# A change to a kernel

A Trainium2 kernel in raw Bass. Each change is traced through the code before it is run; then its result is given, and at the end why.

## The inputs

From the reference program:

~~~python
D_MODEL = 1024
BATCH = 1
SEQ = 512
DEPTH = 2
GLA_HEADS = 4
GLA_DK = 64
GLA_DV = 128
GLA_GATE_RANK = 16
GLA_GATE_TEMP = 16.0
GLA_CHUNK = 64
NSA_HEADS = 8
NSA_KV_GROUPS = 2
NSA_HPG = NSA_HEADS // NSA_KV_GROUPS
NSA_DH = 64
NSA_CMP_BLOCK = 32
NSA_CMP_STRIDE = 16
NSA_CMP_HIDDEN = 128
NSA_SEL_BLOCK = 64
NSA_TOPN = 16
NSA_WINDOW = 512
NSA_QBLOCK = 128
NSA_BRANCHES = 3
SGU_WIDTH = 2 * D_MODEL
SGU_GROUPS = 8
SGU_CHUNK = 128
FFN_HIDDEN = 4 * D_MODEL
NORM_EPS = 1e-6
NEG_BIG = -1e30
POS_BIG = 1e30
EVEN_PROJ_SIZES = (GLA_HEADS * GLA_DK, GLA_HEADS * GLA_DK, GLA_HEADS * GLA_DV, GLA_GATE_RANK, GLA_HEADS * GLA_DV, NSA_HEADS * NSA_DH, NSA_KV_GROUPS * NSA_DH, NSA_KV_GROUPS * NSA_DH, NSA_KV_GROUPS * NSA_DH, NSA_KV_GROUPS * NSA_DH, NSA_KV_GROUPS * NSA_DH, NSA_KV_GROUPS * NSA_DH, NSA_HEADS * NSA_BRANCHES)
EVEN_PROJ_WIDTH = sum(EVEN_PROJ_SIZES)
EVEN_MIX_WIDTH = GLA_HEADS * GLA_DV + NSA_HEADS * NSA_DH
DEPTH_2 = 1
GRID_W = 64
HEAD_DIM = 64
def setup_inputs(seed=0):
    out = dict(first_inputs(seed))
    for name, value in second_inputs(seed + 1).items():
        if name != "x":
            out[name + "_2"] = value
    return out
def setup_inputs(seed=0):
    import zlib
    import numpy as np
    out = dict(_drawn_inputs(seed))
    spreads = {}
    factors = {'nsa_gate_b': 4.689,
     'o_ln_g': 3.8,
     'o_ln_b': 22.564,
     'ln0_b_2': 2.8,
     'b_in_2': 8.0,
     'na_rpb_2': 42.814,
     'swa_sink_2': 64.0,
     'b_out_2': 3.355,
     'ln1_b_2': 2.782,
     'b_ff1_2': 6.871,
     'b_ff2_2': 3.332,
     'ln2_b_2': 2.795}
    for name, (base, spread) in spreads.items():
        noise = np.random.default_rng([zlib.crc32(name.encode()), seed]).standard_normal(out[name].shape)
        drawn = base * np.exp(spread * noise) if base else spread * noise
        out[name] = jnp.asarray(drawn.astype(out[name].dtype))
    for name, factor in factors.items():
        out[name] = (out[name] * factor).astype(out[name].dtype)
    return out
~~~

## The kernel

This version passes the check below. Parts that the changes do not touch are left out, as marked.

~~~python
from contextlib import ExitStack
import numpy as np
import concourse.bass as bass
from concourse import mybir
F32 = mybir.dt.float32
F32R = mybir.dt.float32r
BF16 = mybir.dt.bfloat16
ACT = mybir.ActivationFunctionType
ALU = mybir.AluOpType
AX = mybir.AxisListType
P = 128
T = 512
TB = T // P
D = 1024
KC = D // P
FF = 4 * D
RING = 4
AHEAD = 3
NEG = -1e30
# ... lines 20 to 29 stand in the diff
for _name, _n in STAGES:
    BASE[_name] = NP
# ... lines 32 to 38 left out
CON, NC = {}, 0
# ... lines 40 to 43 left out
ITEM, NI = {}, 0
for _name, _n in [("prep0", 8), ("gla", 4), ("nsa", 4), ("sgu", 16), ("ln0", 8), ("na", 4), ("swa", 4), ("mixed", 8), ("ln1", 8)]:
    ITEM[_name] = NI
    NI += _n
UNITS = []
# ... lines 49 to 53 left out
U_NA = len(UNITS)
# ... lines 55 to 68 left out
def panel_reader(n):
    for name, first, count in [(s, BASE[s], c) for s, c in STAGES]:
        if first <= n < first + count:
            i = n - first
            if name.startswith("ffn"):
                return "act" if i % 16 < 8 else "dve"
            if name == "sgu_in":
# ... lines 76 to 82 stand in the diff
    _r = panel_reader(_n)
    for _e in READS:
        READS[_e].append(READS[_e][-1] + (_r == _e))
# ... lines 86 to 93 stand in the diff
        sems = {}
        def sem(name):
            if name not in sems:
                sems[name] = ctx.enter_context(nc.semaphore(name))
            return sems[name]
        place = [16512]
# ... lines 100 to 107 left out
        raw = keep("raw", [P, RING, KC * P])
        ring = keep("ring", [P, RING, 2, KC * P], F32R)
# ... lines 110 to 115 stand in the diff
        vecs = keep("vecs", [P, NV])
        cons = keep("cons", [P, NC])
# ... lines 118 to 120 left out
        stat = keep("stat", [P, 16, 16])
# ... lines 122 to 124 left out
        def at(name, shape, kb, dt=F32):
            assert shared + int(kb * 1024) + int(np.prod(shape[1:])) * 4 <= nc.sbuf_usable_end, name
            return nc.alloc_sbuf_tensor_at(name, shape, dt, offset=shared + int(kb * 1024))
        xb = at("xb", [P, KC, 2, T], 0, F32R)
        acc = at("acc", [P, KC, T], 32)
# ... lines 130 to 140 left out
        g_r = at("g_r", [P, 4, T], 64)
        n_q = at("n_q", [P, 4, T], 16)
# ... lines 143 to 153 stand in the diff
        c_w2 = at("c_w2", [P, 2, HD], 78.75)
        c_pos = at("c_pos", [P, 2, CMP_BLOCK], 79.25)
        g_wg = at("g_wg", [16, 2 * P], 80)
        n_gate = at("n_gate", [P, TB, 24], 79.5)
        n_p = at("n_p", [P, 2, T], 48)
        n_pt = at("n_pt", [P, 2, T], 52)
        n_o = at("n_o", [P, TB, 8, HD], 56)
# ... lines 161 to 181 left out
        ps = [ctx.enter_context(nc.psum_tensor(f"ps{i}", [P, T], F32)) for i in range(8)]
        ident = cons[:, CON["ident"]:CON["ident"] + P]
# ... lines 184 to 189 left out
        hi_done, lo_done = sem("hi_done"), sem("lo_done")
        panel_done = sem("panel_done")
        taken = {"act": sem("act_taken"), "dve": sem("dve_taken")}
        setup = sem("setup")
        def act_split(act, n, more=0, panels_more=0):
            m = n + AHEAD
            if m >= NP:
                return
            act.wait_ge(landed[m % RING], 16 * (m // RING + 1) + more)
            if m >= RING:
                act.wait_ge(panel_done, m - RING + 1 + panels_more)
            nc.scalar.activation(ring[:, m % RING, 0], raw[:, m % RING], ACT.Copy).then_inc(hi_done, 1)
        def dve_split(dve, n, more=0):
            m = n + AHEAD
            if m >= NP:
                return
            dve.wait_ge(hi_done, m + 1 + more)
# ... lines 207 to 216 stand in the diff
                pe_free(pe, n, free_more)
            pe.wait_ge(lo_done, n + 1 + more)
            bank = ps[BANK[n]] if bank is None else bank
            blocks = list(blocks)
            for i, k in enumerate(blocks):
                if ready is not None:
                    pe.wait_ge(ready[0], ready[1] + k + 1)
                for w, xx in ((0, 0), (0, 1), (1, 0)):
                    mm = nc.tensor.matmul(bank[:, :], ring[:, n % RING, w, k * P:(k + 1) * P], operand[:, k, xx],
                                          start=(i == 0 and w == 0 and xx == 0),
                                          stop=(i == len(blocks) - 1 and w == 1))
            if last:
                mm.then_inc(panel_done, 1)
# ... lines 230 to 237 left out
            act.wait_ge(sem("xf_ready"), i + 1)
# ... lines 239 to 241 left out
            nc.gpsimd.tensor_tensor(dst[:, 1], src, dst[:, 0].bitcast(F32), ALU.subtract).then_inc(sem("xlo_ready"), 1)
        def xf_free(dve, i):
            if i >= 4:
                dve.wait_ge(sem("xlo_ready"), i - 3)
        def item_ready(name):
            return (sem("xlo_ready"), ITEM[name])
        def act_square(act, i, k, src):
            if 8 * i + k >= 2:
                act.wait_ge(sem("sq_summed"), 8 * i + k - 1)
            nc.scalar.activation(sq[:, k % 2], src, ACT.Square).then_inc(sem("sq_ready"), 1)
        def act_squares(act, i, src, wait=None):
# ... lines 253 to 257 left out
        def act_sd(act, i, eps, src=None):
# ... lines 259 to 268 left out
        def pe_square(pe, i, k):
            pe.wait_ge(sem("sq_ready"), 8 * i + k + 1)
            pe_sum(pe, sq[:, k % 2], k).then_inc(sem("sq_summed"), 1)
# ... lines 272 to 282 left out
            mm.then_inc(sem("spread"), 1)
# ... lines 284 to 287 left out
            dve.wait_ge(sem("spread"), SPREAD[name] + 1)
# ... lines 289 to 301 left out
            dve.wait_ge(sem("spread"), SPREAD[name] + 1)
# ... lines 303 to 308 left out
                    .then_inc(sem("xf_ready"), 1)
# ... lines 310 to 347 left out
        def act_items(act, name, dst, src, n=KC, first=0):
            for k in range(n):
                act_item(act, ITEM[name] + k, dst[:, first + k], src(ITEM[name] + k))
        def pool_items(pool, name, dst, src, n=KC, first=0):
# ... lines 352 to 367 left out
        def dve_ln(dve, chain, m, name, g, src=h):
# ... lines 369 to 371 left out
            dve.wait_ge(sem("spread"), SPREAD[f"mean{m}"] + 1)
# ... lines 373 to 382 left out
                                               op0=ALU.mult, op1=ALU.mult).then_inc(sem("xf_ready"), 1)
# ... lines 384 to 386 left out
                act.wait_ge(sem("xf_ready"), i + 1)
# ... lines 388 to 513 left out
                pe.wait_ge(sem("at_out"), u_)
# ... lines 515 to 530 left out
        def pe_attention(pe, first, last, probs, turned, beside=None):
            for i in range(first, last + 2):
                if i < last:
                    pe_scores(pe, i)
                if beside is not None:
                    beside(i - first)
                if first <= i - 1 < last:
                    pe_turn(pe, i - 1, probs)
                if i - 2 >= first:
                    pe_values(pe, i - 2, turned)
        NMAX, SUM, SINK, DEN, REC, WGT = range(6)
        def act_attention(act, first, last, probs, turned, beside=None):
            for i in range(first, last + 2):
                if i < last:
                    kind, g, p, t, k0, nk, head = UNITS[i]
                    s = i % 4
                    act.wait_ge(sem("at_max"), i + 1)
                    if i >= 2:
                        act.wait_ge(sem("at_turn"), i - 1)
                    src = a_s[:, i % 2, 0:nk] if kind == "na" else ps[4 + i % 2][:, 0:nk]
                    nc.scalar.activation(probs[:, i % 2, 0:nk], src, ACT.Exp, bias=stat[:, NMAX, s:s + 1],
                                         accum_out=stat[:, SUM, s:s + 1]).then_inc(sem("at_probs"), 1)
                    if kind == "swa":
                        nc.scalar.activation(stat[:, SINK, s:s + 1], col("sink", head), ACT.Exp,
                                             bias=stat[:, NMAX, s:s + 1]).then_inc(sem("at_sink"), 1)
                if first <= i - 1 < last:
                    nk = UNITS[i - 1][5]
                    act.wait_ge(sem("at_turn"), i)
                    if i >= 3:
                        act.wait_ge(sem("at_values"), i - 2)
                    nc.scalar.activation(turned[:, (i - 1) % 2, 0:nk], ps[6 + (i - 1) % 2][:, 0:nk], ACT.Copy)\
                        .then_inc(sem("at_turned"), 1)
                if beside is not None:
                    beside(i - first)
        def dve_attention(dve, chain, first, last, o, beside=None):
            for i in range(first, last + 2):
# ... lines 567 to 587 left out
                if i - 2 >= first:
                    w = i - 2
                    kind, g, p, t, k0, nk, head = UNITS[w]
                    s = w % 4
                    dve.wait_ge(sem("at_values"), w + 1)
                    den = stat[:, SUM, s:s + 1]
                    if kind == "swa":
                        dve.wait_ge(sem("at_sink"), w - U_SWA + 1)
                        chain(nc.vector.tensor_tensor(stat[:, DEN, s:s + 1], den, stat[:, SINK, s:s + 1], ALU.add))
                        den = stat[:, DEN, s:s + 1]
                    chain(nc.vector.reciprocal(stat[:, REC, s:s + 1], den))
                    res = ps[2][:, 0:HD]
                    dst = o[:, t, head]
# ... lines 601 to 608 stand in the diff
                        nc.vector.tensor_scalar(dst, res, stat[:, REC, s:s + 1], None, ALU.mult)\
                            .then_inc(sem("at_out"), 1)
                if beside is not None:
                    beside(i - first)
        def pe_outs(pe, o, count, wait):
            pe.wait_ge(*wait)
            for k in range(4):
                i = count + k
                if i >= 2:
                    pe.wait_ge(sem("xf_out"), i - 1)
                for t in range(TB):
                    mm = nc.tensor.transpose(ps[4 + i % 2][:, t * P:(t + 1) * P], o[:, t, k * P:(k + 1) * P], ident)
                mm.then_inc(sem("outs_turned"), 1)
        def dve_outs(dve, name, count, scale=None):
            for k in range(4):
                i = ITEM[name] + k
                xf_free(dve, i)
                dve.wait_ge(sem("outs_turned"), count + k + 1)
                bank = ps[4 + (count + k) % 2][:, :]
                if scale is None:
                    ins = nc.vector.tensor_copy(xf[:, i % 4], bank)
# ... lines 630 to 632 left out
                ins.then_inc(sem("xf_ready"), 1)
                dve.wait_ge(sem("xf_ready"), i + 1)
                dve.sem_inc(sem("xf_out"), 1)
# ... lines 636 to 650 left out
                pe.wait_ge(sem("v_done"), v - 1)
# ... lines 652 to 658 left out
                .then_inc(sem("v_done"), 1)
        M0, M2 = BASE["mix0_in"], BASE["mix2_in"]
        block = ctx.enter_context(nc.Block())
        @block.sync
        def _(sp):
# ... lines 664 to 669 left out
            def turn(first):
                for s in range(RING):
                    sp.wait_ge(lo_done, first + s - RING + 1)
# ... lines 673 to 676 left out
            for n in range(NP // RING * RING, NP):
                sp.wait_ge(lo_done, n - RING + 1)
                sp.dma_start(raw[:, n % RING], stream[n]).then_inc(landed[n % RING], 16)
# ... lines 680 to 682 left out
            sp.wait_ge(sem("stored"), 16 * KC)
        @block.gpsimd
# ... lines 685 to 708 stand in the diff
            pool.memset(acc[:, :, :], 0.0).then_inc(sem("acc_zero"), 1)
            pool_residual(pool, 1)
            pool.wait_ge(sem("h_ready"), 2 * KC)
            pool.dma_start(gb[:, :, :], ln_gb).then_inc(sem("sgu_in"), 16)
            pool.dma_start(wst[:, :, :], w_s).then_inc(sem("wst_in"), 16)
            pool.dma_start(bs[:, :], b_s).then_inc(sem("sgu_in"), 16)
# ... lines 715 to 717 left out
            for t in range(TB):
                pool.wait_ge(sem("vn_ready"), t + 1)
                if t == 0:
                    pool.wait_ge(sem("sgu_in"), 32)
# ... lines 722 to 758 left out
        def _(pe):
# ... lines 760 to 775 left out
                pe.wait_ge(sem("v_done"), 4)
# ... lines 777 to 799 left out
                        pe.wait_ge(sem("gla_out_taken"), 2 * (t - 2) + odd + 1)
# ... lines 801 to 812 left out
            for i in range(23):
# ... lines 814 to 825 left out
                        gla_increment(c)
# ... lines 827 to 888 stand in the diff
            pe_spread(pe, "post1")
            B = BASE["sgu_in"]
# ... lines 891 to 898 left out
            pe_pair(pe, B, (sem("pre_lo"), KC), lambda k: pe_square(pe, 4, k))
# ... lines 900 to 931 left out
                             (sem("xlo_ready"), ITEM["sgu"] + KC * half) if k == 0 else None)
# ... lines 933 to 936 left out
            pe_ffn(pe, "ffn1", (sem("pre_lo"), 2 * KC), lambda k: pe_square(pe, 6, k), norm=7)
# ... lines 938 to 948 left out
            pe.wait_ge(sem("v_done"), 10)
# ... lines 950 to 965 left out
            pe_outs(pe, a_o[:, :, :, :].rearrange("p t h d -> p t (h d)"), 8, (sem("at_out"), U_SWA))
            pe.wait_ge(sem("xf_out"), 12)
            pe.wait_ge(sem("v_done"), 11)
# ... lines 969 to 973 left out
            pe_outs(pe, w_o[:, :, :, :].rearrange("p t h d -> p t (h d)"), 12, (sem("at_out"), NU))
# ... lines 975 to 994 left out
        def _(act):
# ... lines 996 to 1004 left out
            def copy_out(n, dst, func=ACT.Copy, **kw):
                act.wait_ge(panel_done, n + 1)
                return nc.scalar.activation(dst, ps[BANK[n]][:, :], func, **kw).then_inc(taken["act"], 1)
# ... lines 1008 to 1042 left out
                        .then_inc(sem("gla_out_taken"), 1)
            for i in range(23):
# ... lines 1045 to 1083 left out
                if i == 19:
                    act.wait_ge(sem("gla_ssq"), TB)
# ... lines 1086 to 1112 stand in the diff
            act_ffn(act, "ffn0", norm=3)
            act.wait_ge(sem("corrected"), 1)
# ... lines 1115 to 1118 left out
            for i in range(2 * KC):
                act_split(act, B + i)
                act.wait_ge(taken["dve"], READS["dve"][B + i + 1])
                if i >= 2:
                    act.wait_ge(sem("vt_turn"), i - 1)
                nc.scalar.activation(sq[:, i % 2], xf[:, 2 + i % 2], ACT.Gelu_apprx_tanh).then_inc(sem("v_gelu"), 1)
# ... lines 1125 to 1166 left out
            def beside(i, first, count, take):
                if i < NA_UNITS:
                    for b in blocks_beside(i, count, NA_UNITS):
                        if b % KC == 0:
                            act_split(act, first + b // KC)
                        if b % KC == KC - 1:
                            take(b // KC)
# ... lines 1174 to 1204 left out
                act.wait_ge(sem("xf_ready"), i + 1)
                nc.scalar.activation(h[:, k], tile(i), ACT.Identity, bias=col("ln2_b", k)).then_inc(sem("y_ready"), 1)
        @block.vector
        def _(dve):
# ... lines 1209 to 1257 left out
                dve.wait_ge(sem("gla_out_taken"), 2 * t + 2)
# ... lines 1259 to 1261 left out
            def gla_norm(t):
                v = g_o[:, t].rearrange("p (h d) -> p h d", h=4)
                nc.vector.tensor_tensor(v, v, stat[:, 4, 4 * t:4 * t + 4].unsqueeze(2).to_broadcast([P, 4, P]),
                                        ALU.mult).then_inc(sem("gla_o_ready"), 1)
            for i in range(23):
# ... lines 1267 to 1275 left out
                    for c in range(2 * (i - 12), min(2 * (i - 12) + 2, 2 * TB - 1)):
                        gla_step(c)
# ... lines 1278 to 1283 stand in the diff
                    for t in range(TB):
                        gla_norm(t)
# ... lines 1286 to 1350 stand in the diff
            dve.wait_ge(sem("acc_zero"), 1)
            dve_ffn(dve, "ffn0")
# ... lines 1353 to 1369 left out
                    dve.wait_ge(sem("spread"), SPREAD["pre2"] + 1)
# ... lines 1371 to 1399 left out
            dve.wait_ge(sem("sgu_in"), 32)
# ... lines 1401 to 1409 left out
                nc.vector.tensor_tensor(u[:, k], u[:, k], sq[:, k % 2], ALU.mult).then_inc(sem("xf_ready"), 1)
# ... lines 1411 to 1443 left out
            def beside(i, first, count):
                if i < NA_UNITS:
                    for b in blocks_beside(i, count, NA_UNITS):
                        if b % KC == 0:
                            dve_split(dve, first + b // KC)
# ... lines 1449 to 1481 left out
                    .then_inc(sem("xf_ready"), 1)
# ... lines 1483 to 1485 left out
            for k in range(KC):
                dve_split(dve, B + k)
                dve.wait_ge(panel_done, B + k + 1)
                nc.vector.tensor_tensor(h[:, k], h[:, k], ps[(B + k) % 4][:, :], ALU.add).then_inc(taken["dve"], 1)
            dve_ln(dve, chain, 1, "ln1", "ln1_g")
            for k in range(KC):
                dve.wait_ge(sem("ln_h"), KC + k + 1)
                ins = nc.vector.tensor_scalar(acc[:, k], h[:, k], ALPHA, col("b_ff2", k), ALU.mult, ALU.add)
            chain(ins)
            dve_ffn(dve, "ffn2")
            dve_ln(dve, chain, 2, None, "ln2_g", acc)
def packed(inputs):
    f = {k: np.asarray(v) for k, v in inputs.items()}
    def panels(w, cols=None):
# ... lines 1500 to 1505 stand in the diff
    def ffn(w1, w2):
        parts = []
        for g in range(FF // D):
            parts += [panels(w1[:, g * D:(g + 1) * D]), panels(w2[g * D:(g + 1) * D])]
        return parts
    r = np.arange
    w = f["e_w_in"][0]
    misc = np.concatenate([1024 + r(32), 2832 + r(24), 2728 + r(72)])
    even = np.concatenate([misc, r(0, 1024), r(1040, 1552), paired(1552), r(2064, 2832)])
    w2 = f["w_in_2"][0]
    two = np.concatenate([r(0, 1536), paired(1536), r(2048, 2304)])
    gates = np.concatenate([np.concatenate([2304 + c * P + r(P), 3328 + c * P + r(P)]) for c in range(KC)])
    gp = panels(w2, gates)
# ... lines 1519 to 1525 stand in the diff
        return v.reshape(-1, P).T
    gate_b = np.zeros((P, 1), np.float32)
# ... lines 1528 to 1556 left out
        for half in (0, ROPE_HALF):
            rope[hd + half:hd + half + ROPE_HALF, 0] = np.cos(ang).T
            rope[hd + half:hd + half + ROPE_HALF, 1] = np.sin(ang).T
    pos = np.tile(f["nsa_cmp_pos"][0].transpose(2, 0, 1), (2, 1, 1))
# ... lines 1561 to 1565 left out
        row, cc = divmod(p, NA_W)
# ... lines 1567 to 1590 left out
~~~

## The check

Each version is built for the chip and then run in the instruction-level simulator with its race detector on. The run must end, and the outputs must be finite and agree with the reference within bounds. A version can fail by a data race, a semaphore race, a deadlock, NaN or inf, wrong values, a read of memory that it has not written, or a refusal by the build. The simulator fills memory that was never written with NaN and refuses most reads of bytes that still belong to an earlier tile. The race detector takes semaphore waits and drains, with what follows from them, as order. Queue order serves between TensorE's matmuls and transposes, except in the row-tile case below; on another engine it does not order a compute instruction's write after an earlier compute instruction's read, whatever the distance. It also counts as data races, when nothing orders them, two engines on one PSUM bank and 32-partition quadrant, reads included; two matmuls from different row tiles of one tiling mode into one bank and quadrant; and two Pool instructions in which different Q7 cores both read or both write the same 16 partitions, the cores being counted from each operand's start partition. A wait on an engine's compute instruction covers its earlier compute instructions. Most reads of SBUF or PSUM bytes last written under another tensor's name are refused, padding included.

## Change 1, to the kernel above

~~~diff
--- before.py
+++ after.py
@@ -20,10 +20,12 @@
 HD = 64
 GLA_CHUNK = 64
 CMP_BLOCK, CMP_STRIDE, N_CMP = 32, 16, 31
+CMP_STEP = 8
+CMP_STEPS = 2 * CMP_BLOCK // CMP_STEP
 NA_W, NA_ROWS, NA_KW = 64, 8, 16
 ROPE_HALF = 8
 ALPHA = float(2.0 ** 0.25)
-STAGES = [("mix0_in", 23), ("mix0_out", 8), ("ffn0", 64), ("sgu_in", 32), ("sgu_out", 16), ("ffn1", 64),
+STAGES = [("mix0_in", 23), ("mix0_gla", 4), ("mix0_nsa", 4), ("ffn0", 64), ("sgu_in", 32), ("sgu_out", 16), ("ffn1", 64),
           ("mix2_in", 18), ("mix2_gate", 16), ("mix2_branch", 8),
           ("mix2_out", 8), ("ffn2", 64)]
 BASE, NP = {}, 0
@@ -76,7 +78,7 @@
                 return "dve"
             if name == "sgu_out":
                 return "act" if i < 8 else "dve"
-            return "dve" if name in ("mix2_branch", "mix2_out") else "act"
+            return "dve" if name in ("mix0_nsa", "mix2_branch", "mix2_out") else "act"
     raise AssertionError(n)
 READS = {"act": [0], "dve": [0]}
 for _n in range(NP):
@@ -86,8 +88,15 @@
 NA_UNITS = U_SWA - U_NA
 BESIDE = set(range(BASE["mix2_in"] + 12, BASE["mix2_branch"]))
 BANK = [n % 2 if n in BESIDE else n % 4 for n in range(NP)]
+BANKS = [{b} for b in BANK]
+for _j in range(4):
+    BANKS[BASE["mix0_gla"] + _j] = {0, 1}
+    BANKS[BASE["mix0_nsa"] + _j] = {2 * (_j % 2), 2 * (_j % 2) + 1}
 def blocks_beside(i, count, units):
     return range(i * count * KC // units, (i + 1) * count * KC // units)
+CMP_AT = {"blocks": 0, "hidden": 2, "gelu": 31, "turn": 33, "copy": 34, "kv": 35, "kv_copy": 36}
+SCORE_AT = (38, 45)
+OUT_AT = [52 + 2 * i for i in range(6)]
 NA_END = [next(i for i in range(NA_UNITS) if KC * c + KC - 1 in blocks_beside(i, 6, NA_UNITS)) for c in range(6)]
 def build(nc, stream, x, vec, con, rope, cmp_pos, cmp_w1, cmp_w2, gate_w, ln_gb, w_s, b_s, rpb, out, stop=None):
     with ExitStack() as ctx:
@@ -110,6 +119,7 @@
         xf_at = place[0]
         xf = keep("xf", [P, 4, T])
         sq = keep("sq", [P, 2, T])
+        diag_at = place[0]
         diag = keep("diag", [P, TB, P])
         rs = keep("rs", [P, T])
         misc = keep("misc", [P, T])
@@ -143,11 +153,13 @@
         n_c = at("n_c", [P, 2, T], 72)
         n_k = at("n_k", [P, 2, T], 24)
         n_v = at("n_v", [P, 2, TB, P], 28)
-        c_w1 = [at("c_w1k", [P, CMP_BLOCK, P], 32), at("c_w1v", [P, CMP_BLOCK, P], 48)]
-        c_bl = at("c_bl", [P, 2, CMP_BLOCK, 32], 64)
-        c_s = at("c_s", [P, 2, TB, 4, 32], 32)
-        c_e = at("c_e", [P, 2, TB, 4, 32], 36)
-        c_pt = at("c_pt", [P, 2, TB, P], 40)
+        c_w1 = at("c_w1", [P, 2, CMP_STEP, P], 64)
+        c_bl = nc.alloc_sbuf_tensor_at("c_bl", [P, 2, CMP_STEP, 2 * 32], F32, offset=diag_at)
+        c_hg = at("c_hg", [HD, 2, P], 81)
+        c_s = at("c_s", [P, 2, TB, 4, 32], 64)
+        c_e = at("c_e", [P, 2, TB, 4, 32], 68)
+        c_pt = at("c_pt", [P, 2, TB, P], 72)
+        c_x = at("c_x", [P, 2, 4, HD], 64)
         c_g = at("c_g", [P, 2, 2, 32], 76)
         c_kc = at("c_kc", [P, 32], 76.5)
         c_vbd = at("c_vbd", [P, 2, 4, HD], 76.75)
@@ -207,10 +219,11 @@
             nc.vector.tensor_tensor(ring[:, m % RING, 1], raw[:, m % RING], ring[:, m % RING, 0].bitcast(F32),
                                     ALU.subtract).then_inc(lo_done, 1)
         def pe_free(pe, n, more=0):
-            before = [m for m in range(max(0, n - 8), n) if BANK[m] == BANK[n]]
-            if before:
-                r = panel_reader(before[-1])
-                pe.wait_ge(taken[r], READS[r][before[-1] + 1] + more)
+            for bank in sorted(BANKS[n]):
+                before = [m for m in range(max(0, n - 8), n) if bank in BANKS[m]]
+                if before:
+                    r = panel_reader(before[-1])
+                    pe.wait_ge(taken[r], READS[r][before[-1] + 1] + more)
         def pe_panel(pe, n, operand, ready=None, more=0, free_more=0, blocks=range(KC), bank=None, free=True,
                      last=True):
             if free:
@@ -601,8 +614,13 @@
                     if kind in ("sel", "win"):
                         gate = n_gate[:, t, 3 * head + (1 if kind == "sel" else 2):3 * head + (2 if kind == "sel" else 3)]
                         chain(nc.vector.tensor_tensor(stat[:, WGT, s:s + 1], stat[:, REC, s:s + 1], gate, ALU.mult))
-                        if w >= 1:
-                            dve.wait_ge(sem("at_out"), w)
+                        if kind == "sel":
+                            nc.vector.tensor_scalar(dst, res, stat[:, WGT, s:s + 1], None, ALU.mult)\
+                                .then_inc(sem("at_out"), 1)
+                            if beside is not None:
+                                beside(i - first)
+                            continue
+                        dve.wait_ge(sem("at_out"), w)
                         nc.vector.scalar_tensor_tensor(out=dst, in0=res, scalar=stat[:, WGT, s:s + 1], in1=dst,
                                                        op0=ALU.mult, op1=ALU.add).then_inc(sem("at_out"), 1)
                     else:
@@ -685,24 +703,32 @@
         def _(pool):
             chain = Chain(pool, "pool_chain")
             pool.dma_start(g_wg[:, :], gate_w).then_inc(sem("gate_w_in"), 16)
-            pool.dma_start(c_w2[:, :, :], cmp_w2).then_inc(sem("cmp_in0"), 16)
-            pool.dma_start(c_pos[:, :, :], cmp_pos).then_inc(sem("cmp_in0"), 16)
+            pool.dma_start(c_w2[:, :, :], cmp_w2).then_inc(sem("cmp_in"), 16)
+            pool.dma_start(c_pos[:, :, :], cmp_pos).then_inc(sem("cmp_in"), 16)
             pool.memset(g_at[:, :, :, :], 0.0)
             pool.memset(g_ke[:, :, :, :, :], 0.0).then_inc(sem("gla_zero"), 1)
             pool_items(pool, "prep0", xa, tile)
+            pool.wait_ge(sem("spread"), 1)
+            pool.memset(c_bl[:, :, :, :], 0.0).then_inc(sem("cmp_zero"), 1)
+            pool.memset(c_vbd[:, :, :, :], 0.0).then_inc(sem("cmp_zero"), 1)
             pool.wait_ge(sem("gla_scores_out"), 8)
+            pool.wait_ge(sem("cmp_zero"), 2)
             for r in (0, HD):
                 v = g_at[r:r + HD, :, :, r:r + HD].rearrange("p a t i -> p (a t) i")
                 pool.affine_select(out=v, in_=v, compare_op=ALU.is_ge, fill=0.0, base=0,
                                    pattern=[[0, 4 * TB], [1, HD]], channel_multiplier=-1)\
                     .then_inc(sem("gla_masked"), 1)
-            pool.wait_ge(sem("gla_out_taken"), 2 * TB)
-            pool.dma_start(c_w1[0][:, :, :], cmp_w1[0]).then_inc(sem("cmp_in0"), 16)
-            pool.wait_ge(sem("outs_turned"), 4)
-            pool.dma_start(c_w1[1][:, :, :], cmp_w1[1]).then_inc(sem("cmp_in1"), 16)
+            pool.wait_ge(sem("xf_ready"), ITEM["gla"] + 4)
+            def load_w1(q):
+                i, first = divmod(q * CMP_STEP, CMP_BLOCK)
+                pool.dma_start(c_w1[:, q % 2], cmp_w1[i][:, first:first + CMP_STEP])\
+                    .then_inc(sem(f"cmp_w1_in{q % 2}"), 16)
+            load_w1(0)
+            load_w1(1)
             pool_items(pool, "gla", xb, tile, 4)
-            pool.memset(c_g[:, :, :, :], 0.0).then_inc(sem("cmp_zero"), 1)
-            pool.memset(c_vbd[:, :, :, :], 0.0).then_inc(sem("cmp_zero"), 1)
+            for q in range(2, CMP_STEPS):
+                pool.wait_ge(sem("cmp_hidden"), q - 1)
+                load_w1(q)
             pool_items(pool, "nsa", xb, tile, 4, 4)
             pool_residual(pool, 0)
             pool.wait_ge(sem("h_ready"), KC)
@@ -827,62 +853,117 @@
                 if i in (16, 17):
                     gla_output(2 * (i - 16))
                     gla_output(2 * (i - 16) + 1)
+                if i == 19:
+                    pe.wait_ge(sem("gla_out_taken"), 2 * TB)
+                    for t in range(TB):
+                        mm = nc.tensor.transpose(ps[4][:, t * P:(t + 1) * P], misc[:, t * P:(t + 1) * P], ident)
+                    mm.then_inc(sem("gates_turned"), 1)
+            pe.wait_ge(sem("gates_out"), 1)
             pe.wait_ge(sem("gla_out_taken"), 2 * TB)
             pe_value(pe, 20)
             pe_outs(pe, g_o, 0, (sem("gla_o_ready"), TB))
             pe_value(pe, 22)
-            pe.wait_ge(sem("xf_out"), 4)
-            for i in range(2):
-                pe.wait_ge(sem(f"cmp_in{i}"), 16 if i else 48)
-                pe.wait_ge(sem("cmp_blocks"), i + 1)
+            def gla_out_block(b):
+                n, k = BASE["mix0_gla"] + b // KC, b % KC
+                if k == 0:
+                    pe_free(pe, n)
+                    pe.wait_ge(lo_done, n + 1)
+                    if b == 0:
+                        pe.wait_ge(sem("xlo_ready"), ITEM["gla"] + 4)
+                for w, xx in ((0, 0), (0, 1), (1, 0)):
+                    mm = nc.tensor.matmul(ps[k // 4][:, :], ring[:, n % RING, w, k * P:(k + 1) * P],
+                                          xb[:, k % 4, xx], start=(k % 4 == 0 and w == 0 and xx == 0),
+                                          stop=(k % 4 == 3 and w == 1))
+                if k == KC - 1:
+                    mm.then_inc(panel_done, 1)
+            def cmp_hidden(q):
+                pe.wait_ge(sem("cmp_blocks"), q + 1)
+                pe.wait_ge(sem(f"cmp_w1_in{q % 2}"), 16 * (q // 2 + 1))
+                i, first = divmod(q * CMP_STEP, CMP_BLOCK)
+                for pos in range(CMP_STEP):
+                    mm = nc.tensor.matmul(ps[3][0:HD, i * P:(i + 1) * P], c_bl[:, q % 2, pos], c_w1[:, q % 2, pos],
+                                          start=(first + pos == 0), stop=(first + pos == CMP_BLOCK - 1))
+                mm.then_inc(sem("cmp_hidden"), 1)
+            def cmp_turn():
+                pe.wait_ge(sem("cmp_gelu"), 1)
+                for i in range(2):
+                    mm = nc.tensor.transpose(ps[3][:, i * HD:(i + 1) * HD], c_hg[:, i], ident[0:HD, 0:HD])
+                mm.then_inc(sem("cmp_turned"), 1)
+            def cmp_kv():
+                pe.wait_ge(sem("cmp_copied"), 1)
                 for g in range(2):
-                    for pos in range(CMP_BLOCK):
-                        mm = nc.tensor.matmul(ps[2 * i + g][:, 0:N_CMP], c_w1[i][HD * g:HD * g + HD, pos],
-                                              c_bl[HD * g:HD * g + HD, i, pos, 0:N_CMP], start=(pos == 0),
-                                              stop=(pos == CMP_BLOCK - 1))
-                    mm.then_inc(sem("cmp_hidden"), 1)
-            pe.wait_ge(sem("cmp_gelu"), 4)
-            for g in range(2):
-                mm = nc.tensor.matmul(ps[4][HD * g:HD * g + HD, 0:32], c_w2[:, 0], c_g[:, 0, g], start=True, stop=True)
-            mm.then_inc(sem("cmp_kv"), 1)
-            for g in range(2):
-                for j in range(4):
-                    mm = nc.tensor.matmul(ps[5][32 * j:32 * j + 32, g * HD:(g + 1) * HD], c_g[:, 1, g], c_w2[:, 1],
-                                          start=True, stop=True)
-            mm.then_inc(sem("cmp_kv"), 1)
-            pe.wait_ge(sem("cmp_kv_ready"), 2)
-            for g in range(2):
+                    mm = nc.tensor.matmul(ps[3][HD * g:HD * g + HD, 0:32], c_w2[:, 0], c_g[:, 0, g], start=True,
+                                          stop=True)
+                for g in range(2):
+                    for j in range(4):
+                        mm = nc.tensor.matmul(ps[3][32 * j:32 * j + 32, P + g * HD:P + (g + 1) * HD], c_g[:, 1, g],
+                                              c_w2[:, 1], start=True, stop=True)
+                mm.then_inc(sem("cmp_kv"), 1)
+            def cmp_score(g):
+                if g == 0:
+                    pe.wait_ge(sem("cmp_kv_ready"), 1)
+                else:
+                    pe.wait_ge(sem("cmp_probs_turned"), 1)
                 r = slice(HD * g, HD * g + HD)
                 for t in range(TB):
                     for j in range(4):
-                        mm = nc.tensor.matmul(ps[6 + g][:, (4 * t + j) * 32:(4 * t + j + 1) * 32],
+                        mm = nc.tensor.matmul(ps[3][:, (4 * t + j) * 32:(4 * t + j + 1) * 32],
                                               n_q[r, j, t * P:(t + 1) * P], c_kc[r, :], start=True, stop=True)
                 mm.then_inc(sem("cmp_scores"), 1)
-            for t in range(TB):
-                mm = nc.tensor.transpose(ps[t % 2][:, t * P:(t + 1) * P], misc[:, t * P:(t + 1) * P], ident)
-            mm.then_inc(sem("gates_turned"), 1)
-            for g in range(2):
+            def cmp_turn_probs(g):
                 pe.wait_ge(sem("cmp_probs"), g + 1)
                 for t in range(TB):
-                    mm = nc.tensor.transpose(ps[2 + g][:, t * P:(t + 1) * P],
+                    mm = nc.tensor.transpose(ps[3][:, t * P:(t + 1) * P],
                                              c_e[:, g, t].rearrange("p h c -> p (h c)"), ident)
-                mm.then_inc(sem("cmp_turn"), 1)
-            for g in range(2):
-                pe.wait_ge(sem("cmp_turned"), g + 1)
-                for t in range(TB):
-                    i = 4 * g + t
-                    if i >= 2:
-                        pe.wait_ge(sem("cmp_out_taken"), i - 1)
-                    nc.tensor.matmul(ps[4 + i % 2][:, 0:256], c_pt[:, g, t],
-                                     c_vbd[:, g].rearrange("p h d -> p (h d)"), start=True, stop=True)\
-                        .then_inc(sem("cmp_out"), 1)
-            pe.wait_ge(sem("cmp_out_taken"), 8)
-            pe_attention(pe, 0, U_NA, n_p, n_pt)
-            pe_outs(pe, n_o[:, :, :, :].rearrange("p t h d -> p t (h d)"), 4, (sem("at_out"), U_NA))
-            for k in range(KC):
-                pe_panel(pe, BASE["mix0_out"] + k, xb, item_ready("gla") if k == 0 else None)
-                if k >= 1:
-                    pe_square(pe, 1, k - 1)
+                mm.then_inc(sem("cmp_probs_turn"), 1)
+            def cmp_output(i):
+                t, g = divmod(i, 2)
+                if i == 0:
+                    pe.wait_ge(sem("cmp_probs_turned"), 2)
+                if i >= 2:
+                    pe.wait_ge(sem("cmp_out_taken"), i - 1)
+                nc.tensor.matmul(ps[3][:, 256 * g:256 * g + 256], c_pt[:, g, t],
+                                 c_vbd[:, g].rearrange("p h d -> p (h d)"), start=True, stop=True)\
+                    .then_inc(sem("cmp_out"), 1)
+            def beside_nsa(i):
+                if i % 2 == 0 and i < U_NA:
+                    gla_out_block(i // 2)
+                q, part = divmod(i - CMP_AT["hidden"], 4)
+                if part == 0 and 0 <= q < CMP_STEPS:
+                    cmp_hidden(q)
+                if i == CMP_AT["turn"]:
+                    cmp_turn()
+                if i == CMP_AT["kv"]:
+                    cmp_kv()
+                for g in range(2):
+                    if i == SCORE_AT[g]:
+                        cmp_score(g)
+                    if i == SCORE_AT[g] + 4:
+                        cmp_turn_probs(g)
+                if i in OUT_AT:
+                    cmp_output(OUT_AT.index(i))
+            pe.wait_ge(sem("xf_out"), 4)
+            pe.wait_ge(sem("v_done"), 6)
+            pe_attention(pe, 0, U_NA, n_p, n_pt, beside_nsa)
+            cmp_output(6)
+            cmp_output(7)
+            pe_outs(pe, n_o[:, :, :, :].rearrange("p t h d -> p t (h d)"), 4, (sem("cmp_added"), 8))
+            for j in range(4):
+                n = BASE["mix0_nsa"] + j
+                pe_free(pe, n)
+                pe.wait_ge(lo_done, n + 1)
+                for k in range(KC):
+                    if j == 0 and k < 4:
+                        pe.wait_ge(sem("xlo_ready"), ITEM["nsa"] + k + 1)
+                    for w, xx in ((0, 0), (0, 1), (1, 0)):
+                        mm = nc.tensor.matmul(ps[2 * (j % 2) + k // 4][:, :], ring[:, n % RING, w, k * P:(k + 1) * P],
+                                              xb[:, 4 + k % 4, xx], start=(k % 4 == 0 and w == 0 and xx == 0),
+                                              stop=(k % 4 == 3 and w == 1))
+                mm.then_inc(panel_done, 1)
+                if j >= 1:
+                    pe_square(pe, 1, 2 * j - 2)
+                    pe_square(pe, 1, 2 * j - 1)
+            pe_square(pe, 1, KC - 2)
             pe_square(pe, 1, KC - 1)
             pe_spread(pe, "post0")
             pe_ffn(pe, "ffn0", (sem("pre_lo"), 0), lambda k: pe_square(pe, 2, k), norm=3)
@@ -1086,27 +1167,38 @@
                     nc.scalar.activation(stat[:, 1, 0:16], stat[:, 0, 0:16], ACT.Sqrt, scale=1.0 / P,
                                          bias=con_col("eps6")).then_inc(sem("gla_sd"), 1)
             act_items(act, "gla", xb, tile, 4)
-            act.wait_ge(sem("cmp_zero"), 2)
-            for i in range(2):
+            def beside_nsa(i):
+                j, part = divmod(i, 16)
+                n = BASE["mix0_gla"] + j
+                if part == 0 and j < 4:
+                    act_split(act, n)
+                if part == 15:
+                    act.wait_ge(panel_done, n + 1)
+                    nc.scalar.activation(acc[:, 2 * j], ps[0][:, :], ACT.Copy)
+                    nc.scalar.activation(acc[:, 2 * j + 1], ps[1][:, :], ACT.Copy).then_inc(taken["act"], 1)
+                if i == CMP_AT["gelu"]:
+                    act.wait_ge(sem("cmp_hidden"), CMP_STEPS)
+                    nc.scalar.activation(c_hg[:, :, :], ps[3][0:HD, 0:2 * P].rearrange("p (i d) -> p i d", i=2),
+                                         ACT.Gelu_apprx_tanh).then_inc(sem("cmp_gelu"), 1)
                 for g in range(2):
-                    act.wait_ge(sem("cmp_hidden"), 2 * i + g + 1)
-                    nc.scalar.activation(c_g[:, i, g, 0:N_CMP], ps[2 * i + g][:, 0:N_CMP], ACT.Gelu_apprx_tanh)\
-                        .then_inc(sem("cmp_gelu"), 1)
-            for g in range(2):
-                act.wait_ge(sem("cmp_centred"), g + 1)
-                nc.scalar.activation(c_e[:, g], c_s[:, g], ACT.Exp).then_inc(sem("cmp_exp"), 1)
-            for g in range(2):
-                act.wait_ge(sem("cmp_turn"), g + 1)
-                nc.scalar.activation(c_pt[:, g], ps[2 + g][:, :].rearrange("p (t q) -> p t q", t=TB), ACT.Copy)\
-                    .then_inc(sem("cmp_turned"), 1)
-            act_attention(act, 0, U_NA, n_p, n_pt)
+                    if i == SCORE_AT[g] + 2:
+                        act.wait_ge(sem("cmp_centred"), g + 1)
+                        nc.scalar.activation(c_e[:, g], c_s[:, g], ACT.Exp).then_inc(sem("cmp_exp"), 1)
+                    if i == SCORE_AT[g] + 5:
+                        act.wait_ge(sem("cmp_probs_turn"), g + 1)
+                        nc.scalar.activation(c_pt[:, g], ps[3][:, :].rearrange("p (t q) -> p t q", t=TB), ACT.Copy)\
+                            .then_inc(sem("cmp_probs_turned"), 1)
+            act_attention(act, 0, U_NA, n_p, n_pt, beside_nsa)
             act_items(act, "nsa", xb, tile, 4, 4)
-            for k in range(KC):
-                n = BASE["mix0_out"] + k
-                act_split(act, n)
-                act.wait_ge(panel_done, n + 1)
-                act_square(act, 1, k, ps[BANK[n]][:, :])
-                copy_out(n, acc[:, k])
+            def act_squares_pair(j):
+                act.wait_ge(taken["dve"], READS["dve"][BASE["mix0_nsa"] + j + 1])
+                act_square(act, 1, 2 * j, acc[:, 2 * j])
+                act_square(act, 1, 2 * j + 1, acc[:, 2 * j + 1])
+            for j in range(4):
+                act_split(act, BASE["mix0_nsa"] + j)
+                if j >= 1:
+                    act_squares_pair(j - 1)
+            act_squares_pair(3)
             act_sd(act, 1, "eps6")
             act_between(act, 0, 0, 2, 2)
             act_sd(act, 2, "eps6")
@@ -1278,6 +1370,12 @@
                 if i in (17, 18):
                     gla_squares(2 * (i - 17))
                     gla_squares(2 * (i - 17) + 1)
+                if i == 19:
+                    dve.wait_ge(sem("gates_turned"), 1)
+                    for t in range(TB):
+                        ins = nc.vector.tensor_copy(n_gate[:, t], ps[4][:, t * P + 32:t * P + 56])
+                    chain(ins)
+                    dve.sem_inc(sem("gates_out"), 1)
                 if i == 20:
                     dve.wait_ge(sem("gla_sd"), 1)
                     chain(nc.vector.reciprocal(stat[:, 4, 0:16], stat[:, 1, 0:16]))
@@ -1286,65 +1384,100 @@
             dve_value(dve, 20, n_v[:, 0])
             dve_outs(dve, "gla", 0, lambda k: (col("gla_norm", k), g_r[:, k]))
             dve_value(dve, 22, n_v[:, 1])
-            dve.wait_ge(sem("cmp_in0"), 48)
-            for i in range(2):
+            def cmp_blocks(q):
+                if q == 0:
+                    dve.wait_ge(sem("cmp_zero"), 2)
+                    dve.wait_ge(sem("cmp_in"), 32)
+                    dve.wait_ge(taken["act"], READS["act"][M0 + 23])
+                if q >= 2:
+                    dve.wait_ge(sem("cmp_hidden"), q - 1)
+                i, first = divmod(q * CMP_STEP, CMP_BLOCK)
+                half, at_s = divmod(first, CMP_STRIDE)
                 src = n_c[:, i].rearrange("p (c s) -> p s c", s=CMP_STRIDE)
-                for half in range(2):
-                    sl = slice(CMP_STRIDE * half, CMP_STRIDE * half + CMP_STRIDE)
-                    ins = nc.vector.tensor_tensor(c_bl[:, i, sl, 0:N_CMP], src[:, :, half:half + N_CMP],
-                                                  c_pos[:, i, sl].unsqueeze(2).to_broadcast([P, CMP_STRIDE, N_CMP]),
-                                                  ALU.add)
+                for g in range(2):
+                    r = slice(HD * g, HD * g + HD)
+                    ins = nc.vector.tensor_tensor(c_bl[r, q % 2, :, 32 * g:32 * g + N_CMP],
+                                                  src[r, at_s:at_s + CMP_STEP, half:half + N_CMP],
+                                                  c_pos[r, i, first:first + CMP_STEP].unsqueeze(2)
+                                                  .to_broadcast([HD, CMP_STEP, N_CMP]), ALU.add)
                 ins.then_inc(sem("cmp_blocks"), 1)
-            dve.wait_ge(sem("cmp_kv"), 1)
-            nc.vector.tensor_copy(c_kc[:, :], ps[4][:, 0:32]).then_inc(sem("cmp_kv_ready"), 1)
-            dve.wait_ge(sem("cmp_kv"), 2)
-            for j in range(4):
-                r = slice(32 * j, 32 * j + 32)
-                ins = nc.vector.tensor_copy(c_vbd[r, :, j], ps[5][r, 0:2 * HD].rearrange("p (g d) -> p g d", g=2))
-            ins.then_inc(sem("cmp_kv_ready"), 1)
-            for g in range(2):
+            def cmp_copy():
+                dve.wait_ge(sem("cmp_turned"), 1)
+                nc.vector.tensor_copy(c_g[:, :, :, :].rearrange("p i g c -> p (i g c)"), ps[3][:, 0:2 * HD])\
+                    .then_inc(sem("cmp_copied"), 1)
+            def cmp_kv_copy():
+                dve.wait_ge(sem("cmp_kv"), 1)
+                nc.vector.tensor_copy(c_kc[:, :], ps[3][:, 0:32])
+                for j in range(4):
+                    r = slice(32 * j, 32 * j + 32)
+                    ins = nc.vector.tensor_copy(c_vbd[r, :, j], ps[3][r, P:2 * P].rearrange("p (g d) -> p g d", g=2))
+                ins.then_inc(sem("cmp_kv_ready"), 1)
+            def cmp_centre(g):
                 dve.wait_ge(sem("cmp_scores"), g + 1)
                 for t in range(TB):
                     neg = cons[:, CON["cmpneg"] + 32 * t:CON["cmpneg"] + 32 * t + 32].unsqueeze(1)
-                    ins = nc.vector.tensor_tensor(c_s[:, g, t], ps[6 + g][:, t * P:(t + 1) * P]
+                    ins = nc.vector.tensor_tensor(c_s[:, g, t], ps[3][:, t * P:(t + 1) * P]
                                                   .rearrange("p (h c) -> p h c", h=4), neg.to_broadcast([P, 4, 32]),
                                                   ALU.add)
                 chain(ins)
                 flat = c_s[:, g].rearrange("p t h c -> p (t h) c")
-                chain(nc.vector.tensor_reduce(stat[:, g, 0:16], flat, AX.X, ALU.max))
-                nc.vector.tensor_tensor(flat, flat, stat[:, g, 0:16].unsqueeze(2).to_broadcast([P, 16, 32]),
+                chain(nc.vector.tensor_reduce(stat[:, 7, 0:16], flat, AX.X, ALU.max))
+                nc.vector.tensor_tensor(flat, flat, stat[:, 7, 0:16].unsqueeze(2).to_broadcast([P, 16, 32]),
                                         ALU.subtract).then_inc(sem("cmp_centred"), 1)
-            dve.wait_ge(sem("gates_turned"), 1)
-            for t in range(TB):
-                ins = nc.vector.tensor_copy(n_gate[:, t], ps[t % 2][:, t * P + 32:t * P + 56])
-            chain(ins)
-            for g in range(2):
+            def cmp_normalise(g):
                 dve.wait_ge(sem("cmp_exp"), g + 1)
                 for t in range(TB):
                     one = cons[:, CON["cmpone"] + 32 * t:CON["cmpone"] + 32 * t + 32].unsqueeze(1)
                     ins = nc.vector.tensor_tensor(c_e[:, g, t], c_e[:, g, t], one.to_broadcast([P, 4, 32]), ALU.mult)
                 chain(ins)
                 flat = c_e[:, g].rearrange("p t h c -> p (t h) c")
-                chain(nc.vector.tensor_reduce(stat[:, 2 + g, 0:16], flat, AX.X, ALU.add))
-                chain(nc.vector.tensor_scalar(stat[:, 4 + g, 0:16], stat[:, 2 + g, 0:16], 1e-30, None, ALU.max))
-                chain(nc.vector.reciprocal(stat[:, 6 + g, 0:16] if g == 0 else stat[:, 9, 0:16],
-                                           stat[:, 4 + g, 0:16]))
-                rec = stat[:, 6, 0:16] if g == 0 else stat[:, 9, 0:16]
+                den, kept, rec = (stat[:, row, 0:16] for row in (7, 9, 10))
+                chain(nc.vector.tensor_reduce(den, flat, AX.X, ALU.add))
+                chain(nc.vector.tensor_scalar(kept, den, 1e-30, None, ALU.max))
+                chain(nc.vector.reciprocal(rec, kept))
                 nc.vector.tensor_tensor(flat, flat, rec.unsqueeze(2).to_broadcast([P, 16, 32]), ALU.mult)\
                     .then_inc(sem("cmp_probs"), 1)
-            for g in range(2):
-                for t in range(TB):
-                    i = 4 * g + t
-                    dve.wait_ge(sem("cmp_out"), i + 1)
-                    gate = n_gate[:, t, 12 * g:12 * g + 12:3].unsqueeze(2).to_broadcast([P, 4, HD])
-                    nc.vector.tensor_tensor(n_o[:, t, 4 * g:4 * g + 4],
-                                            ps[4 + i % 2][:, 0:256].rearrange("p (h d) -> p h d", h=4), gate,
-                                            ALU.mult).then_inc(sem("cmp_out_taken"), 1)
-            dve.wait_ge(sem("cmp_out_taken"), 8)
-            dve_attention(dve, chain, 0, U_NA, n_o)
+            def cmp_add(i):
+                t, g = divmod(i, 2)
+                dve.wait_ge(sem("cmp_out"), i + 1)
+                dve.wait_ge(sem("at_out"), 16 * (t + 1))
+                if i >= 2:
+                    dve.wait_ge(sem("cmp_added"), i - 1)
+                gate = n_gate[:, t, 12 * g:12 * g + 12:3].unsqueeze(2).to_broadcast([P, 4, HD])
+                nc.vector.tensor_tensor(c_x[:, g], ps[3][:, 256 * g:256 * g + 256].rearrange("p (h d) -> p h d", h=4),
+                                        gate, ALU.mult).then_inc(sem("cmp_out_taken"), 1)
+                dve.wait_ge(sem("cmp_out_taken"), i + 1)
+                dst = n_o[:, t, 4 * g:4 * g + 4]
+                nc.vector.tensor_tensor(dst, dst, c_x[:, g], ALU.add).then_inc(sem("cmp_added"), 1)
+            def beside_nsa(i):
+                j, part = divmod(i, 16)
+                if part == 0 and j < 4:
+                    dve_split(dve, BASE["mix0_gla"] + j)
+                q, part = divmod(i - CMP_AT["blocks"], 4)
+                if part == 0 and 0 <= q < CMP_STEPS:
+                    cmp_blocks(q)
+                if i == CMP_AT["copy"]:
+                    cmp_copy()
+                if i == CMP_AT["kv_copy"]:
+                    cmp_kv_copy()
+                for g in range(2):
+                    if i == SCORE_AT[g] + 1:
+                        cmp_centre(g)
+                    if i == SCORE_AT[g] + 3:
+                        cmp_normalise(g)
+                if i - 1 in OUT_AT:
+                    cmp_add(OUT_AT.index(i - 1))
+            dve_attention(dve, chain, 0, U_NA, n_o, beside_nsa)
+            cmp_add(6)
+            cmp_add(7)
             dve_outs(dve, "nsa", 4)
-            for k in range(KC):
-                dve_split(dve, BASE["mix0_out"] + k)
+            for j in range(4):
+                n = BASE["mix0_nsa"] + j
+                dve_split(dve, n)
+                dve.wait_ge(panel_done, n + 1)
+                for k in (2 * j, 2 * j + 1):
+                    ins = nc.vector.tensor_tensor(acc[:, k], acc[:, k], ps[2 * (j % 2) + k % 2][:, :], ALU.add)
+                ins.then_inc(taken["dve"], 1)
             dve_rms(dve, chain, 1, "post0")
             dve_between(dve, 1, 0, 2)
             dve_deferred(dve, chain, 2)
@@ -1500,6 +1633,8 @@
         w = w if cols is None else w[:, cols]
         n = w.shape[1] // P
         return w.reshape(KC, P, n, P).transpose(2, 1, 0, 3).reshape(n, P, KC * P)
+    def halves(w):
+        return w.reshape(4, P, 4, 2, P).transpose(2, 1, 3, 0, 4).reshape(4, P, KC * P)
     def paired(first):
         hd = np.arange(8 * HD).reshape(2, 4, HD).transpose(1, 0, 2).reshape(-1)
         return first + hd
@@ -1519,7 +1654,7 @@
     branch = panels(np.concatenate([f["w_branch_na_2"][0], f["w_branch_swa_2"][0]], 0))
     ow = f["o_w_out"][0]
     stream = np.concatenate(
-        [panels(w, even), panels(f["e_w_out"][0]), *ffn(f["ffn_w1"][0], f["ffn_w2"][0]), panels(f["o_w_in"][0], np.concatenate([2 * D + r(2 * D), r(2 * D)])),
+        [panels(w, even), halves(f["e_w_out"][0][:512]), halves(f["e_w_out"][0][512:]), *ffn(f["ffn_w1"][0], f["ffn_w2"][0]), panels(f["o_w_in"][0], np.concatenate([2 * D + r(2 * D), r(2 * D)])),
          panels(ow[:D]), panels(ow[D:]), *ffn(f["ffn_w1"][1], f["ffn_w2"][1]), panels(w2, two), gp, branch,
          panels(f["w_out_2"][0]), *ffn(f["w_ff1_2"][0], f["w_ff2_2"][0])])
     def cols(v):
~~~

### Trace

1. Hunks in order.
- Constants: `CMP_STEP = 8`, `CMP_STEPS = 8`; `mix0_out` (8 panels) becomes `mix0_gla` (4) and `mix0_nsa` (4).
- `panel_reader`: `mix0_nsa` is read by dve, `mix0_gla` by act.
- `BANKS` sets, `CMP_AT`, `SCORE_AT = (38, 45)`, `OUT_AT = [52, 54, 56, 58, 60, 62]`.
- `diag_at` recorded.
- SBUF: `c_w1` 64–72 KB, `c_bl` over `diag`, `c_hg` at 81, `c_s` 64–68, `c_e` 68–72, `c_pt` 72–76, `c_x` 64–66.
- `pe_free` waits per bank.
- `dve_attention`: "sel" units overwrite `dst`.
- Pool: memsets of `c_bl` and `c_vbd`, streamed `c_w1` loads, semaphores `cmp_in`, `cmp_w1_in0/1`, `cmp_zero`.
- PE: gate transposes move to `i == 19` in `ps[4]`; all compression work moves to `ps[3]`, beside attention except for `cmp_output(6)` and `cmp_output(7)` after it; `mix0_gla` uses `ps[0]`, `ps[1]`.
- ACT: `beside_nsa`; squares read `acc`.
- DVE: gate copy, compression helpers, `cmp_add`, `acc +=`.
- Host: `halves`.

2. Shapes. `halves`: w[k·128+p, j·256+h·128+c] lands in panel j at column block h·4+k. `gla_out_block` uses block k, bank `k // 4`, operand `xb[:, k % 4]`, so bank h holds output chunk 2j+h, which ACT copies to `acc[:, 2j+h]`. Consistent. `c_bl` holds 2·8·64·4 = 4096 B from `diag_at`, while `diag` is [P, 4, 128] = 2048 B, so it also covers `rs` and ends where `misc` starts, if `keep` packs without padding. The memset follows `spread >= 1`; the readers of `diag` and `rs` around it are left out.

3. Unit count. `cmp_add(7)` has t = 3 and waits `at_out >= 64`; four `mix0_gla` panels need b = 0..31 at even i < U_NA. Both fit U_NA = 64. The definition of `UNITS` is left out, so the sel-before-win order is not checked.

4. `c_w1` / `c_bl` ring. PE `cmp_hidden(q)` runs at i = 2, 6, …, 30; DVE `cmp_blocks(q)` at i = 0, 4, …, 28. For q = 2, DVE and Pool both wait `cmp_hidden >= 1`, the reader of slot 0. For q = 7 both wait 6, and PE waits `cmp_w1_in1 >= 64`, the fourth load on that semaphore, one in flight at a time. The `g_r` bytes at 64–72 KB are released by `pool.wait_ge(sem("xf_ready"), ITEM["gla"] + 4)`. The slots are protected.

5. Accumulation in `ps[3][0:HD]`. Group i = 0 (q 0..3, columns 0:128) ends before group i = 1 starts at q = 4. The Trainium skill, "PSUM — Partial Sum Buffer", states that a starting matmul clears bits and leaves data, so columns 0:128 survive for the gelu. Whether `pe_scores` or `pe_values` use `ps[3]` is in lines left out; the printed ones use banks 2, 4, 5, 6, 7.

6. `ps[3]` hand-offs up to i = 50, each a wait on the previous accessor: hidden → gelu (`cmp_hidden`, 8) → turn (`cmp_gelu`) → DVE copy (`cmp_turned`) → kv (`cmp_copied`) → kv_copy (`cmp_kv`) → score 0 (`cmp_kv_ready`, on the last of five copies) → centre (`cmp_scores`) → exp → normalise → `cmp_turn_probs(0)` (`cmp_probs`, later on DVE than centre) → ACT copy → score 1 (`cmp_probs_turned`, 1) → the same chain → `cmp_output(0)` (`cmp_probs_turned`, 2). Trips rise along the chain (31, 33, 34, 35, 36, 38–43, 45–50), leaving no cycle. `c_g` is fully written by `cmp_copy`, which replaces the removed memset. Columns 31 and 63 of `c_bl` are zero from the memset, awaited through `cmp_zero >= 2`.

7. `cmp_output(i)` writes `ps[3][:, 256 * g:256 * g + 256]`, g = i % 2, on 128 partitions. `cmp_add(i)` reads that range on DVE and increments `cmp_out_taken`. PE waits only `if i >= 2: pe.wait_ge(sem("cmp_out_taken"), i - 1)`, which covers `cmp_add(i - 2)`. Before the change outputs alternated banks, `ps[4 + i % 2]`; now both halves share bank 3. The same PSUM page says a different address in one bank and quadrant still collides, and the check counts it. Is output i ordered after the read in `cmp_add(i - 1)` by another wait?

8. In-loop cases. `cmp_add(0)` is issued in DVE trip 53, after `at_out` of unit 51. `cmp_output(1)` is in PE trip 54, after `pe_scores(54)` and before `pe_values(52)`. What PE can know at that point: `pe_values(51)` needs at most `at_out >= 51` (unit 50, DVE trip 52); `pe_turn(52)` needs `at_probs` of unit 52, behind `at_max >= 53`, which comes from the head of DVE trip 52; ACT trip 53 waits `at_max >= 54`, the head of DVE trip 53, ahead of `beside(53)`. The waits of `pe_scores` are left out, but to cover the read they would need DVE work of trip 54, whose maximum needs those very scores. No printed wait orders this pair.

9. Tail, where no attention wait intervenes. PE trip 65 runs `pe_values(63)`, then `cmp_output(6)` waits `cmp_out_taken >= 5` and writes columns 0:256. `cmp_output(7)` waits `cmp_out_taken >= 6`, met by `cmp_add(5)` in DVE trip 63, and writes columns 256:512. DVE `cmp_add(6)` waits `cmp_out >= 7` (output 6 only), `at_out >= 64` and `cmp_added >= 5`, then reads columns 0:256. `at_out >= 64` follows `at_values` of unit 63, a matmul issued before output 7, so it does not cover it. PE does not wait for `cmp_out_taken >= 7` either. The PE write and the DVE read of bank 3, all four quadrants, have no order in either direction.

10. `c_x` over `c_s`: the last `c_s` read of those bytes (ACT exp, g = 0) precedes `cmp_exp`, which DVE awaited. Slot reuse waits `cmp_added >= i - 1`, and the add waits `cmp_out_taken >= i + 1`. Both close.

11. Banks 0 and 1. Panel j ends at PE trip 16j+14; ACT copies at 16j+15; `pe_free` at 16j+16 waits `taken["act"]` for that panel. For `mix0_nsa` j = 1, bank 2's predecessor within eight panels goes through `pe_free`, bank 3 has none there, and the attention and `cmp_add` reads are covered by `pe_outs` waiting `cmp_added >= 8`. The DVE read of `acc` follows ACT's copies through `panel_done`: panel nsa 0 waited `taken["act"]` for gla 3.

12. Gates in `ps[4]` at `i == 19`: PE waits `gla_out_taken >= 8`, DVE waits `gates_turned`, PE waits `gates_out` after the loop. The writer of `misc` and other `ps[4]` users in trips 19–22 are left out.

13. Attention waits. The `continue` for "sel" still calls `beside`. "win" waits `at_out >= w` before its read of `dst`. `at_out` counts one per unit as before.

14. Weighing. Step 9 is an unordered pair on every schedule, since it follows from the waits alone; step 8 shows the same fault probably arising earlier, at outputs 1 to 5. Aliasing of `c_bl` over `diag` and `rs` and the placement of `c_hg` depend on lines left out and rank lower. No deadlock or illegal operand appeared. The forecast is a PSUM bank conflict on `ps[3]` between `cmp_output` and `cmp_add`, reported as a data race.

Verdict before the run: it fails with a data race (chance of passing: 5 in 100).

### Result

The version failed with a data race.

~~~text
PsumBankConflict: PSUM bank conflict (core 0): DVE READ(ps3) and the earlier PE WRITE(ps3) both use PSUM bank 3, partitions 0-31, and nothing orders them: the earlier instruction is PE instruction #1260 and engine DVE is only synchronized with PE instructions through #1254.
Prior Instruction I-2142 :  PE Matmult out=[dt.float32@ps3_set+256:[[512, 128], [1, 256]]] in=[dt.float32@c_vbd_93_set+256:[[512, 128], [1, 256]], dt.float32@c_pt_89_set+512:[[1024, 128], [1, 128]]] start_tensor_calc=True stop_tensor_calc=True tile_size=(128, 128) tile_position=(0, 0)  update:S[cmp_out]++1
Current Instruction I-14124 : DVE TensorTensor wait:S[at_out]>=16 out=[dt.float32@c_x_90_set:[[512, 128], [1, 256]]] in=[dt.float32@ps3_set:[[512, 128], [1, 256]], dt.float32@n_gate_97_set:[[96, 128], [3, 4], [0, 64]]] op=AluOpType.mult  update:S[cmp_out_taken]++1
~~~

## Trying a fix

Step 8 found it: the PE write at `ps3_set+256` (#1260) is `cmp_output(1)`, and the DVE read of `ps3` waiting `at_out` >= 16 is `cmp_add(0)`, ordered only through #1254. Output i must await read i - 1; the same wait closes step 9.

~~~diff
--- before.py
+++ after.py
@@ -921,6 +921,6 @@
                 if i == 0:
                     pe.wait_ge(sem("cmp_probs_turned"), 2)
-                if i >= 2:
-                    pe.wait_ge(sem("cmp_out_taken"), i - 1)
+                if i >= 1:
+                    pe.wait_ge(sem("cmp_out_taken"), i)
                 nc.tensor.matmul(ps[3][:, 256 * g:256 * g + 256], c_pt[:, g, t],
                                  c_vbd[:, g].rearrange("p h d -> p (h d)"), start=True, stop=True)\
~~~

Each output now follows the DVE read of the previous one, whichever half of bank 3 it uses. The risk is a deadlock: in the loop `cmp_output(i)` is in PE trip 52 + 2i and `cmp_add(i - 1)` in DVE trip 51 + 2i, which needs only earlier PE work; in the tail `cmp_add(6)` needs output 6 and `at_out` 64. No cycle appears. A later fault in `mix0_nsa` could still have been hidden. Chance of passing: 80 in 100.

The patched version passed the check.

The run confirms that the printed waits order every output after the preceding read of `ps[3]`, in the loop and in the tail, without a deadlock; the patched version was not run on a chip. The patch cures the fault and keeps the change. The argument against a deadlock rested in part on left-out lines, namely the head of `dve_attention` and the waits of `pe_scores`, `pe_turn` and `pe_values`; the passing run bears it out. The rule asks only for an order, in either direction. A DVE wait for `cmp_out` >= 8 before `cmp_add(6)` would also order the tail pair, but that one wait leaves the pairs in the loop as they were.

## Why change 1 failed

The deciding rule is in the Trainium skill, "PSUM — Partial Sum Buffer": two engines on one bank and quadrant collide even at disjoint columns. The old kernel alternated banks with `ps[4 + i % 2]`, so a wait for the read two outputs back freed the whole bank that was written next. By that page an overlap on a chip raises `PSUM_COLLISION` and can give the reader wrong data; whether the two overlap in time there is not run.

The trace in hindsight. The forecast was right, by the real cause. Step 7 found the shared bank and the wait covering only `cmp_add(i - 2)`, and step 8 named the reported pair. Step 14 ranked it behind the tail pair of step 9, which the failing run did not reach; the patched version orders both. Step 8 rested on the left-out waits of `pe_scores`, `pe_turn` and `pe_values` and the left-out head of `dve_attention`; the message settles that none orders the pair. Steps 2, 3, 5 and 12 also rested on left-out lines; the patched version leaves those places alone and passes in the simulator.

To carry over. When two PSUM buffers that alternated between banks are folded into two column halves of one bank, check that each matmul is ordered, by a wait on either side, with the other engine's read of the other half wherever the two share a 32-partition quadrant, since a wait for the read two steps back frees only the bytes.
